# A change to a kernel

A Trainium2 kernel in Tile. Each change is traced through the code before it is run; then its result is given, and at the end why.

## The inputs

From the reference program:

~~~python
D_MODEL = 1024
BATCH = 1
SEQ = 256
DEPTH = 2
DEC_BATCH = 1
DEC_SEQ = 32
PAST_LEN = 512
CHUNK = 64
N_MIXERS = 2
N_A_LAYERS = (DEPTH + 1) // 2
N_B_LAYERS = DEPTH // 2
LRU_WIDTH = D_MODEL
LRU_HEADS = 8
LRU_BLOCK = LRU_WIDTH // LRU_HEADS
LRU_CONV_WIDTH = 4
LRU_C = 8.0
CF_CONV_WIDTH = 31
PEER_HEADS = 8
PEER_NKEYS = 128
PEER_NEXPERTS = PEER_NKEYS * PEER_NKEYS
PEER_DK = 256
PEER_TOPK = 16
PEER_BLOCK = 256
EPS = 1e-6
kernel_name = "hybrid_rglru_conformer_peer_stream"
_first_inputs = setup_inputs
_narrow_inputs = setup_inputs
~~~

The reference program's inputs, by name, type and shape:

~~~text
x_prompt: float32 [1, 256, 1024]
x_sample: float32 [1, 32, 1024]
c_prompt: float32 [1, 1024]
c_sample: float32 [1, 1024]
state_lru_h: float32 [1, 1, 1024]
state_lru_conv: float32 [1, 1, 3, 1024]
state_dwconv: float32 [1, 1, 30, 1024]
ada_w: float32 [2, 1024, 6144]
ada_b: float32 [2, 6144]
norm_mix: float32 [2, 1024]
norm_ffn: float32 [2, 1024]
norm_final: float32 [1024]
lru_w_in: float32 [1, 1024, 2048]
lru_b_in: float32 [1, 2048]
lru_conv_w: float32 [1, 4, 1024]
lru_conv_b: float32 [1, 1024]
lru_gate_a_w: float32 [1, 8, 128, 128]
lru_gate_a_b: float32 [1, 1024]
lru_gate_x_w: float32 [1, 8, 128, 128]
lru_gate_x_b: float32 [1, 1024]
lru_lambda: float32 [1, 1024]
lru_w_out: float32 [1, 1024, 1024]
lru_b_out: float32 [1, 1024]
cf_w_pw1: float32 [1, 1024, 2048]
cf_b_pw1: float32 [1, 2048]
cf_dw_w: float32 [1, 31, 1024]
cf_dw_b: float32 [1, 1024]
cf_ln_g: float32 [1, 1024]
cf_ln_b: float32 [1, 1024]
cf_w_pw2: float32 [1, 1024, 1024]
cf_b_pw2: float32 [1, 1024]
peer_w_q: float32 [2, 1024, 2048]
peer_k1: float32 [2, 128, 128]
peer_k2: float32 [2, 128, 128]
peer_u: float32 [2, 16384, 1024]
peer_v: float32 [2, 16384, 1024]
~~~

## The kernel

This version passes the check below. Parts that the changes do not touch are left out, as marked.

~~~python
import math
from contextlib import ExitStack
import concourse.bass as bass
import concourse.tile as tile
from concourse import mybir
from concourse.masks import make_identity
from concourse._compat import with_exitstack
F32 = mybir.dt.float32
F32R = mybir.dt.float32r
I32 = mybir.dt.int32
U32 = mybir.dt.uint32
AF = mybir.ActivationFunctionType
# ... lines 13 to 16 left out
P = 128
# ... lines 18 to 22 left out
NE = 16384
# ... lines 24 to 26 left out
ET = NE // P
# ... lines 28 to 34 left out
BIG = ET * NP
NB = 2
@with_exitstack
def trunk_kernel(ctx: ExitStack, tc: tile.TileContext, I: dict, O: list):
# ... lines 39 to 41 left out
    const = ctx.enter_context(tc.tile_pool(name="const", bufs=1))
    bigp = ctx.enter_context(tc.tile_pool(name="bigp", bufs=1))
    strm = ctx.enter_context(tc.tile_pool(name="strm", bufs=2))
    work = ctx.enter_context(tc.tile_pool(name="work", bufs=2))
    psA = ctx.enter_context(tc.tile_pool(name="psA", bufs=4, space=PSUM))
    psB = ctx.enter_context(tc.tile_pool(name="psB", bufs=4, space=PSUM))
    drp = ctx.enter_context(tc.tile_pool(name="drp", bufs=1, space=DRAM))
# ... lines 49 to 70 left out
    G.iota(iota, [[1, P]], base=0, channel_multiplier=0, allow_small_or_imprecise_dtypes=True)
    offs = const.tile([P, TOPK], F32, name="offs")
    for i in range(TOPK):
        G.memset(offs[:, i:i + 1], float(OFF[i]))
    dmask = const.tile([P, 32], F32, name="dmask")
    V.tensor_tensor(dmask, ident[:, 0:32], ident[:, 32:64], op=ALU.add)
    V.tensor_tensor(dmask, dmask, ident[:, 64:96], op=ALU.add)
    V.tensor_tensor(dmask, dmask, ident[:, 96:128], op=ALU.add)
    vec_items = []
    vcol = {}
    def vec(name, ap, rows):
        vcol[name] = sum(r for _, _, r in vec_items)
        vec_items.append((name, ap, rows))
    def flat(name):
        ap = I[name]
        return ap.rearrange(" ".join("abcdef"[:len(ap.shape)]) + " -> (" + " ".join("abcdef"[:len(ap.shape)]) + ")")
    def fvec(name, lo=0, n=None, key=None):
        ap = flat(name)
        n = ap.shape[0] if n is None else n
        vec(key or name, ap[lo:lo + n].rearrange("(r p) -> r p", p=P), n // P)
    fvec("c_prompt")
    fvec("c_sample")
    fvec("norm_mix")
    fvec("ada_b")
    for n in ("lru_b_in", "lru_conv_w", "lru_conv_b", "lru_gate_a_b", "lru_gate_x_b", "lru_lambda", "lru_b_out",
              "state_lru_h", "state_lru_conv", "norm_ffn", "norm_final", "cf_b_pw1", "cf_dw_b", "cf_ln_g", "cf_ln_b",
              "cf_b_pw2"):
        fvec(n)
    nrows = sum(r for _, _, r in vec_items)
    nvt = -(-nrows // P)
    vecT = const.tile([P, nvt * P], F32, name="vecT")
    vec_rows = {}
    def load_vec(b, eng):
        rt = vec_rows[b] = scr[:, 2048 + b * P:2048 + (b + 1) * P]
        if nrows < (b + 1) * P:
            V.memset(rt, 0.0)
        r0 = 0
        for name, ap, rows in vec_items:
            lo, hi = max(r0, b * P), min(r0 + rows, (b + 1) * P)
            if lo < hi:
                eng.dma_start(rt[lo - b * P:hi - b * P], ap[lo - r0:hi - r0])
            r0 += rows
    def finish_vec(b):
        pt = bank()
        TE.transpose(pt[:, :P], vec_rows[b], ident)
        V.tensor_copy(vecT[:, b * P:(b + 1) * P], pt[:, :P])
    def vc(name, j=0, n=1):
        return vecT[:, vcol[name] + j:vcol[name] + j + n]
    GRP = ((0, 0, NP), (1, NP, T))
    def v8(off, w=T):
# ... lines 121 to 131 stand in the diff
            self.ops, self.pos, self.last, self.step, self.group = ops, 0, None, -1, group
    items = []
    threads = []
    budget = {"V": 0.0, "S": 0.0, "G": 0.0}
    CAP = {"V": 2.6, "S": 2.6, "G": 2.0}
    rate = {"next": 0}
    def run_threads(n):
        started = {}
        for th in list(threads):
            if th.group is not None:
                k = started.get(th.group[0], 0)
                if k >= th.group[1]:
                    continue
                started[th.group[0]] = k + 1
            while th.pos < len(th.ops):
                op = th.ops[th.pos]
                eng, cost, fn = op[:3]
                if eng == "R":
                    if n < rate["next"]:
                        break
                    rate["next"] = max(rate["next"], n) + cost
                    th.pos += 1
                    continue
                if eng == "C":
                    if not fn():
                        break
                    th.pos += 1
                    continue
                hop = op[3] if len(op) > 3 else (0 if eng == th.last or th.last is None else 1)
                if n < th.step + hop:
                    break
                if eng in budget:
                    if budget[eng] < min(cost, CAP[eng]):
                        break
                    budget[eng] -= cost
                else:
                    for e in budget:
                        budget[e] += cost
                fn()
                th.last, th.step = eng, n
                th.pos += 1
            if th.pos == len(th.ops):
                threads.remove(th)
                if th.group is not None:
                    started[th.group[0]] -= 1
    def drain_threads():
        while threads:
            for e in budget:
                budget[e] = 1e9
            run_threads(drain_threads.n)
            drain_threads.n += 8
        for e in budget:
            budget[e] = 0.0
        rate["next"] = 0
    drain_threads.n = 1 << 30
    def run_stream():
        N = len(items)
        rings, first = {}, {}
        for k, main in enumerate(items):
# ... lines 191 to 199 stand in the diff
            it = items[k]
            f = getattr(it, what)
            if f is not None:
# ... lines 203 to 225 stand in the diff
            if not 0 <= n < N:
                continue
            stage(n, "pe")
            it = items[n]
            for e, u in zip("VSG", it.use):
                budget[e] = min(CAP[e], budget[e] + it.tpe + sum(x.tpe for x in it.extra) - u)
# ... lines 232 to 238 stand in the diff
    def mm3(ps, w, a, n):
        k = 0
        for wi, ais in ((0, (0, 1)), (1, (0,))):
            for c in range(C):
                for ai in ais:
# ... lines 244 to 256 stand in the diff
                    nc.sync.dma_start(r3[32 * q:32 * q + 32],
                                      col[q * 256:(q + 1) * 256].rearrange("(b d) f -> d b f", d=32))
            else:
                nc.sync.dma_start(r3, col.rearrange("(c p) f -> p c f", p=P))
        def split():
            st["w"] = split_w(st["raw"], pool)
# ... lines 263 to 270 stand in the diff
    ring_pos = {}
    def ada_unit(l, u, ring, pre=None, now=False):
        st = {}
        out = []
        for k in range(C):
            pos = ring_pos[ring[0]] = ring_pos.get(ring[0], -1) + 1
            def load(k=k, pos=pos):
                st[k] = bview(ring[1] + pos % ring[2] * 1024, 1024)
                nc.sync.dma_start(st[k], I["ada_w"][l, k * P:(k + 1) * P, u * D:(u + 1) * D])
            def pe(k=k):
                if k == 0:
                    st["ps"] = bank(True)
                for j in range(2):
                    g = k % 2 * 2 + j
                    TE.matmul(st["ps"][32 * g:32 * g + 32, :], scT[:, k, :], st[k][:, j * 512:(j + 1) * 512],
                              start=(k < 2), stop=(k >= C - 2))
            out.append(Item(load, pe, tpe=0.5, ring=(ring[0], ring[2]), pre=pre if k == 0 else None))
        def tr(m):
            def f():
                TE.transpose(st["ps"][:, m * P:(m + 1) * P], st["row", m % 2], ident)
            return f
        def cp(m):
            def f():
                row = st["row", m % 2] = work.tile([P, P], F32, tag="vrow", name="arow")
                S.copy(row, st["ps"][:, m * P:(m + 1) * P])
            return f
        def fin():
            src = st["ps"].rearrange("p (m r h w) -> p r h m w", m=4, r=2, h=2)
            b = vc("ada_b", l * 48 + u * 8, 8).rearrange("p (h m) -> p h m", h=2)
            for g in range(2):
                dst = adaT[l][:, g, u * 8:(u + 1) * 8].rearrange("p (h m) -> p h m", h=2)
                V.tensor_tensor(dst, src[:, 0, :, :, g], b, op=ALU.add)
                V.tensor_tensor(dst, src[:, 1, :, :, g], dst, op=ALU.add)
        def post():
            if now:
                for m in range(4):
                    cp(m)()
                    tr(m)()
                fin()
            else:
                threads.append(Thread([("S", 0.2, cp(0)), ("S", 0.2, cp(1)), ("P", 0.15, tr(0)), ("P", 0.15, tr(1)),
                                       ("S", 0.2, cp(2)), ("S", 0.2, cp(3)), ("P", 0.15, tr(2)), ("P", 0.15, tr(3)),
                                       ("V", 0.4, fin)]))
        out[-1].post = post
        return out
    def ada(l, g, which, c):
        return adaT[l][:, g, which * 8 + c:which * 8 + c + 1]
    def ada8(l, g, which):
        return adaT[l][:, g, which * 8:which * 8 + 8]
    def sq_mm(ps, src8, sq8, c):
# ... lines 321 to 330 left out
        ps = bank()
# ... lines 332 to 335 left out
    def mod_scale(l, gname, sc):
        for g, lo, hi in GRP:
            V.scalar_tensor_tensor(modA[:, g], ada8(l, g, sc), 1.0, vc(gname, l * C, C), op0=ALU.add, op1=ALU.mult)
    def sample_mod(l, x8, r, out8, sh, lo=NP):
        bc = [P, C, NS]
        o = out8[:, :, lo:lo + NS]
# ... lines 342 to 344 left out
    def split_hi(src8, c, lo=0, hi=T):
        S.copy(rnd8[0][:, c, lo:hi], src8[:, c, lo:hi])
    def split_lo(src8, c, lo=0, hi=T):
        V.tensor_tensor(rnd8[1][:, c, lo:hi], src8[:, c, lo:hi], rnd8[0][:, c, lo:hi].bitcast(F32), op=ALU.subtract)
# ... lines 349 to 361 left out
    def to_blocks(fn, dst8, src8, c, lo, hi):
        q, bh = c // 2, c % 2
        for b4 in range(4):
            i0 = slice(32 * b4, 32 * b4 + 32)
            fn(dst8[32 * q:32 * q + 32, 4 * bh + b4, lo:hi], src8[i0, c, lo:hi], b4, i0)
    shp = const.tile([P, 2, C], F32, name="shp")
    def residual(l, x8, tmp8, xm8, ps, c, which, bname, stat):
        for g, lo, hi in GRP:
            V.tensor_scalar(tmp8[:, c, lo:hi], ps[:, lo:hi], vc(bname, c), ada(l, g, which, c),
# ... lines 371 to 406 left out
    eidx = work.tile([P, NS], U32, name="eidx", bufs=1)
    gsel = work.tile([P, NS], F32, name="gsel", bufs=1)
    zs = work.tile([P, NS], F32, name="zs", bufs=1)
    smx = work.tile([P, 2 * HEADS + 2], F32, name="smx", bufs=1)
    gz = big.rearrange("p (i t) -> p i t", t=NP)
    HK = HEADS * TOPK
    def peer_items(l, st, x8, sq8, hT8, hp8, rep8, ada_list):
# ... lines 414 to 417 left out
        def keys():
            kr = [scr[:, 3072 + i * P:3072 + (i + 1) * P] for i in range(2)]
            pt = {}
            def load():
                for i, n in enumerate(("peer_k1", "peer_k2")):
                    nc.sync.dma_start(kr[i], I[n][l])
# ... lines 424 to 427 left out
            return Thread([("D", 0, load), ("P", 0.2, tr, 4),
                           ("V", 0.3, lambda: V.tensor_copy(kT.rearrange("p n k -> p (n k)"), pt[0][:, :2 * P]))])
        st["keys"] = keys
        def begin():
# ... lines 432 to 436 left out
            def lo(b):
# ... lines 438 to 443 left out
            staggered((0, scale), (1, hi), (2, lo))
# ... lines 445 to 486 left out
        def wq_post(h, half):
            def post(ps):
                k = 2 * h + half
                q = scr[:, 1152 + half * T:1152 + (half + 1) * T]
                sc = scr[:, 1728 + half * 256:1728 + half * 256 + 256].rearrange("p (a k) -> p a k", a=2)
                S.copy(q, ps[:, :T])
                def scores():
                    pt = st["sc", k] = bank()
                    for tt in range(2):
                        TE.matmul(pt[:, tt * P:(tt + 1) * P], q[:, tt * P:(tt + 1) * P], kT[:, half],
                                  start=True, stop=True)
                    if k == 0:
                        st["ss"] = bank(True)
                    j = h // 2
                    o = (half * 2 + h % 2) * P
                    TE.matmul(st["ss"][32 * j:32 * j + 32, o:o + P], q[:, NP:T], kT[:, half], start=True, stop=True)
                def ev():
                    S.copy(sc.rearrange("p a k -> p (a k)"), st.pop(("sc", k))[:, :2 * P])
                def top():
                    top16(*[(vals[half][:, tt * HEADS + h], idxs[half][:, tt * HEADS + h], sc[:, tt])
                            for tt in range(2)])
                ops = [("P", 0.7, scores), ("S", 0.35, ev), ("V", 1.4, top)]
                if k == 15:
                    ops += [("S", 0.5, lambda: S.copy(ssc.rearrange("p i h k -> p (i h k)"), st.pop("ss")))]
                    for i in range(2):
                        ops.append(("V", 1.4, lambda i=i: top16(
                            *[(vals[i][:, 2 * HEADS + hl], idxs[i][:, 2 * HEADS + hl], ssc[:, i, hl])
                              for hl in range(2)])))
                    ops.append(("V", 0, start_select))
                threads.append(Thread(ops))
            return post
        def select_ops():
# ... lines 519 to 608 left out
            def ev(tt):
                def f():
                    pt = st.pop(("slot", tt))
# ... lines 612 to 624 left out
        def gate_ops(g):
# ... lines 626 to 650 left out
            def ev():
# ... lines 652 to 656 left out
                if nz < ET:
# ... lines 658 to 671 left out
        def z_item(i):
            s = {}
            def load():
                s["raw"] = raw_tile()
                r3 = s["raw"].rearrange("p (e d) -> p e d", e=4)
                rows = U[l, i * P:(i + 1) * P]
                for q in range(4):
                    nc.sync.dma_start(r3[32 * q:32 * q + 32],
                                      rows[:, q * 256:(q + 1) * 256].rearrange("(eb ee) d -> ee eb d", eb=4))
            def prep():
                s["ut"] = strm.tile([P, 1024], F32, tag="ut", name="ut", bufs=2)
                V.transpose(s["ut"].rearrange("p (b e n) -> p e b n", b=8, e=4),
                            s["raw"].rearrange("p (e b n) -> p e b n", e=4, b=8))
            def split():
                pool_lo = lo_on_pool(i)
                it.use = (1.5, 1.3, 2.4) if pool_lo else (2.6, 1.3, 0)
                s["w"] = split_w(s["ut"], pool_lo)
# ... lines 689 to 692 left out
            def post():
                ps = st["zb"].rearrange("p (i t) -> p i t", i=2)
                nt = st["nt"]
                dst = gz[:, i - 1:i + 1, :]
                if nt < NP:
                    S.activation(dst[:, :, nt:], ps[:, :, nt:], AF.Gelu_apprx_tanh)
                if nt:
                    S.activation(ps[:, :, :nt], ps[:, :, :nt], AF.Gelu_apprx_tanh)
                    V.tensor_tensor(dst[:, :, :nt], ps[:, :, :nt], dst[:, :, :nt], op=ALU.mult)
                st["nz"] = i + 1
            it = Item(load, pe, prep=prep, split=split, post=post if i % 2 else None, tpe=2.9)
            return it
        hs_v = scr[:, 2 * D:3 * D]
        lz = scr[:, 2 * D:3 * D].rearrange("p (s t) -> p s t", s=NS)
        fin = {}
        def s_up(s):
            gt = scr[:, (s % 2) * D:(s % 2 + 1) * D]
            def ga():
                if s == 0:
                    nc.sync.dma_start(hs_v, hsave)
                G.indirect_dma_start(out=gt, out_offset=None, in_=Uf,
                                     in_offset=bass.IndirectOffsetOnAxis(ap=eidx[:, s:s + 1], axis=0))
            def dot():
                V.scalar_tensor_tensor(gt, gt, 1.0, hs_v, op0=ALU.mult, op1=ALU.mult, accum_out=zs[:, s:s + 1])
            ops = [("R", 1.6, None), ("G", 0.1, ga), ("V", 1.3, dot, 2)]
            if s == NS - 1:
                def act():
                    S.activation(zs, zs, AF.Gelu_apprx_tanh)
                def mid():
                    V.tensor_tensor(zs, zs, gsel, op=ALU.mult)
                    V.tensor_tensor(lz, dmask.unsqueeze(1).to_broadcast([P, NS, NS]),
                                    zs.unsqueeze(2).to_broadcast([P, NS, NS]), op=ALU.mult)
                    for j in range(NS):
                        threads.append(Thread(s_down(j), group=("down%d" % l, 2)))
                ops += [("S", 0.2, act, 2), ("V", 1.4, mid, 2)]
            return ops
        def s_down(s):
            gt = scr[:, (s % 2) * D:(s % 2 + 1) * D]
            def ga():
                G.indirect_dma_start(out=gt, out_offset=None, in_=Vf,
                                     in_offset=bass.IndirectOffsetOnAxis(ap=eidx[:, s:s + 1], axis=0))
            def mm():
                if s == 0:
                    st["sps"] = bank()
                for half in range(2):
                    g = 2 * (s % 2) + half
                    TE.matmul(st["sps"][32 * g:32 * g + 32, :], lz[:, s], gt[:, half * 512:(half + 1) * 512],
                              start=(s < 2), stop=(s >= NS - 2))
            ops = [("R", 1.6, None), ("G", 0.1, ga), ("P", 0.9, mm, 3)]
            if s == NS - 1:
                ops += fin["sample"]
            return ops
        acc = [[None, None], [None, None]]
        wsp = {}
# ... lines 747 to 753 stand in the diff
                    assert st["nt"] == NP
                if i % 2 == 0 and i:
                    split_gz()
                s["w"] = split_w(s["raw"])
            def split_gz():
                o = (i // 2 % 4) * 2 * NP
                w = wsp[i // 2] = [r[:, o:o + 2 * NP] for r in rnd]
                src = gz[:, i:i + 2, :].rearrange("p i t -> p (i t)")
                S.copy(w[0], src)
                V.tensor_tensor(w[1], src, w[0].bitcast(F32), op=ALU.subtract)
            def pe():
                if i == 0:
                    for tt in range(2):
                        for half in range(2):
                            acc[tt][half] = bank(True)
                w = wsp[i // 2]
                order = [(b, aa, tt) for b, aa in ((0, (0, 1)), (1, (0,))) for tt in range(2)]
                if i == ET - 1:
                    order.sort(key=lambda o: o[2])
                for b, aa, tt in order:
                    if True:
                        c0 = (i % 2) * NP + tt * P
                        for a in aa:
# ... lines 777 to 783 stand in the diff
            z = z_item(i)
            if i == 0:
                z.pre = begin
            out.append(z)
            if 1 <= i <= HEADS:
                for half in range(2):
                    out.append(dense_item(I["peer_w_q"][l], 2 * i - 2 + half, wq_post(i - 1, half), perm=True,
                                          pool=True))
            elif i:
# ... lines 793 to 800 stand in the diff
        sq, r = scr[:, 0:C * NS].rearrange("p (c t) -> p c t", c=C), scr[:, C * NS:(C + 1) * NS]
        def ev():
            S.copy(tm, st["sps"])
        def tr():
            s["pt"] = bank()
            for c in range(4):
                TE.transpose(s["pt"][:, c * P:(c + 1) * P], tm[:, c * P:(c + 1) * P], ident)
        def up():
            red = scr[:, 3328:3328 + 256].rearrange("p (c h t) -> p c h t", c=4, h=2)
            src = s["pt"].rearrange("p (c b h t) -> p c b h t", c=4, b=2, h=2)
            V.tensor_copy(red, src[:, :, 0])
            V.tensor_tensor(red, red, src[:, :, 1], op=ALU.add)
            for k in range(C):
                V.scalar_tensor_tensor(x8[:, k, NP:T], red[:, k % 4, k // 4], ada(l, 1, 5, k), x8[:, k, NP:T],
                                       op0=ALU.mult, op1=ALU.add)
        def mm():
            s["ps"] = bank()
            for c in range(C):
                TE.matmul(s["ps"][:, :NS], ones, sq[:, c, :], start=(c == 0), stop=(c == C - 1))
        return [("S", 0.5, ev), ("P", 0.6, tr), ("V", 1.5, up),
                ("S", 0.4, lambda: S.activation(sq, x8[:, :, NP:T], AF.Square)), ("P", 0.6, mm),
                ("S", 0.3, lambda: S.activation(r, s["ps"][:, :NS], AF.Sqrt, bias=eps)),
                ("V", 0.3, lambda: V.reciprocal(r, r)), ("X", 0, lambda: done(r), 0)]
    tst = const.tile([P, 8], F32, name="tst")
    def rows_of(col8, dst, o=512):
        s = {}
        def diag(h):
            def f():
                s["d"] = scr[:, o:o + 512]
                for c in range(4):
                    V.tensor_scalar(s["d"][:, c * P:(c + 1) * P], ident, col8[:, 4 * h + c:4 * h + c + 1], None,
                                    op0=ALU.mult)
            return f
        def mm(h):
            def f():
                s["ps"] = bank()
                TE.matmul(s["ps"], ones, s["d"], start=True, stop=True)
            return f
        def ev(h):
            return lambda: S.activation(dst[:, h * 512:(h + 1) * 512], s["ps"], AF.Copy, scale=float(D))
        return [op for h in range(2) for op in (("V", 0.9, diag(h)), ("P", 0.9, mm(h)), ("S", 0.5, ev(h)))]
    def token_rows(x8, xt):
        s = {}
        def tr(tt, h):
            def f():
                s["ps"] = bank()
                for c in range(4):
                    TE.transpose(s["ps"][:, c * P:(c + 1) * P], x8[:, 4 * h + c, tt * P:(tt + 1) * P], ident)
            return f
        def ev(tt, h):
# ... lines 851 to 866 left out
    def with_ada(its, units):
        for k, it in enumerate(its):
            n = 2 if 3 <= k < 10 else 1
            it.extra = units[:n]
            del units[:n]
        for it in its[2 * C:]:
            it.post_first = True
# ... lines 874 to 945 left out
    def rec_post(c):
        def post(ps):
            S.activation(XP[:, c, PO:PO + NP], ps[:, :NP], AF.Identity, bias=vc("lru_b_in", C + c))
            S.activation(XP[:, c, SO:SO + NS], ps[:, NP:T], AF.Identity, bias=vc("lru_b_in", C + c))
            def conv():
                for lo, hi, o0 in ((0, NP, PO), (NP, T, SO)):
                    n = hi - lo
                    V.tensor_scalar(XC[:, c, lo:hi], XP[:, c, o0 - 3:o0 - 3 + n], vc("lru_conv_w", c),
                                    vc("lru_conv_b", c), op0=ALU.mult, op1=ALU.add)
                    for k in range(1, 4):
                        V.scalar_tensor_tensor(XC[:, c, lo:hi], XP[:, c, o0 - 3 + k:o0 - 3 + k + n],
                                               vc("lru_conv_w", k * C + c), XC[:, c, lo:hi], op0=ALU.mult, op1=ALU.add)
            s = {}
            def gates():
                for n in range(2):
                    s[n] = bank()
                    TE.matmul(s[n][:, :T], GW[:, n, c], XC[:, c, :], start=True, stop=True)
            def sig():
                for n, dst, b in ((0, RA, "lru_gate_a_b"), (1, IB, "lru_gate_x_b")):
                    S.activation(dst[:, c, :], s[n][:, :T], AF.Sigmoid, bias=vc(b, c))
                S.activation(ML[:, c, :], RA[:, c, :], AF.Tanh, scale=sp[:, 4, c:c + 1])
            def ib():
                G.tensor_tensor(IB[:, c, :], IB[:, c, :], XC[:, c, :], op=ALU.mult)
                if c == C - 1:
                    lru_tail()
            threads.append(Thread([("V", 1.8, conv), ("P", 1.0, gates), ("S", 1.2, sig), ("G", 0.9, ib)]))
        return post
# ... lines 973 to 987 left out
                                 ALU.mult, ALU.add)
        vops = [("V", 0.75, lambda c=c: v1(c), 0) for c in range(C)]
        sops = [("S", 0.33, lambda c=c: ex(c), 0) for c in range(C)]
        for c in range(C):
            sops += [("C", 0, lambda c=c: n["v1"] >= min(C, c // 4 * 4 + 4)), ("S", 0.33, lambda c=c: sq(c), 0)]
            vops += [("C", 0, lambda c=c: n["sq"] > c), ("V", 0.95, lambda c=c: v2(c), 0)]
        threads.append(Thread(sops))
        threads.append(Thread(vops))
    def gate_post(c):
        def post(ps):
            S.activation(GATE[:, c, :], ps[:, :T], AF.Identity, bias=vc("lru_b_in", c))
        return post
    def pre_wout():
        drain_threads()
        mod_scale(0, "norm_ffn", 4)
        threads.append(stp0["keys"]())
        staggered((0, lambda c: S.activation(GATE[:, c, :], GATE[:, c, :], AF.Gelu_apprx_tanh)),
                  (0, lambda c: V.tensor_tensor(hT8[:, c, :], ML[:, c, :], GATE[:, c, :], op=ALU.mult)),
                  (1, lambda c: split_hi(hT8, c)), (2, lambda c: split_lo(hT8, c)))
    def state0():
        so = scr[:, 3400:3464]
        V.tensor_copy(so[:, 0:8], ML[:, :, NP - 1])
        V.tensor_copy(so[:, 8:16], ML[:, :, T - 1])
        V.tensor_copy(so[:, 16:40].rearrange("p (k c) -> p c k", k=3), XP[:, :, PO + NP - 3:PO + NP])
        V.tensor_copy(so[:, 40:64].rearrange("p (k c) -> p c k", k=3), XP[:, :, SO + NS - 3:SO + NS])
        rows_out(so, 64, [(0, 8, rp(h_p)), (8, 16, rp(h_s)), (16, 40, rp(cv_p)), (40, 64, rp(cv_s))])
    y_p, y_s, h_p, cv_p, dw_p, h_s, cv_s, dw_s = O
    def rp(ap):
        d = " ".join("abcd"[:len(ap.shape)])
        return ap.rearrange(d + " -> (" + d + ")").rearrange("(r p) -> r p", p=P)
    load_vec(0, nc.scalar)
    finish_vec(0)
    x_in()
    def pre_ada0():
        start0()
    stp0, stp1 = {}, {}
    ra, rb, rc = ("ada0", 11056, 6), ("ada1", 0, 4), ("ada2", 60 * NP, 6)
    a00 = ada_unit(0, 0, ra, pre=pre_ada0, now=True) + ada_unit(0, 1, ra, now=True)
    a00[6].pre = x_T
    a00[12].pre = lru_consts
    items += a00
    a01 = [it for u in (2, 4, 3) for it in ada_unit(0, u, rb)]
    d = []
    for c in range(C):
        d.append(dense_item(w_in, C + c, rec_post(c),
                            pre=(lambda: norm0(hT8)) if c == 0 else None))
    for c in range(C):
        d.append(dense_item(w_in, c, gate_post(c)))
    for c in range(C):
        d.append(dense_item(w_out, c, (lambda c: lambda ps: residual(0, x8, sq8, hp8, ps, c, 2, "lru_b_out", stp0))(c),
# ... lines 1038 to 1043 stand in the diff
    pre_b = it0[0].pre
    def pre_peer0():
        drain_threads()
        pre_b()
    it0[0].pre = pre_peer0
    BY_V, BY_SHIFT = (0, 1, 2, 7), (3, 4, 5, 6)
    o = 0
    DWW = bview(o, 4 * 1024).rearrange("p (c q j m) -> p c q j m", c=4, q=4, j=8); o += 4096
    SW = 30 + NP + 30 + NS
    GLU = v8(o, SW); o += C * SW
    x8b = v8(o); o += C * T
    tms = bview(o, 512); o += 512
    TMB = bview(o, 2 * D).rearrange("p (a d) -> p a d", a=2)
    RTS = bview(o, 5 * P)
    SH = bview(o, 16 * SW).rearrange("p (c q t) -> p c q t", c=4, q=4); o += 16 * SW
    XTO = o
    XTB = bview(o, 2 * D).rearrange("p (a d) -> p a d", a=2); o += 2 * D
    G2R = bview(o, D); o += D
    hs8 = v8(o, NS); o += C * NS
    rd = ("ada3", o, 4); o += 4096
    assert o <= HP
    D8 = v8(XT0)
    DPO, DSO = 30, 30 + NP + 30
    OW = SW - 30
    wv = scr[:, 3072:3072 + 2 * P].rearrange("p (b r) -> p b r", b=2)
    TAPS = scr[:, 3584:3584 + 4 * CW]
    CA = [scr[:, 640 + i * 320:640 + i * 320 + OW] for i in range(2)]
    CG, CT = scr[:, 3072:3072 + OW], [bview(XTO + i * 320, OW) for i in range(9)]
    CM, CD, CV = (scr[:, 1536 + (i + 1) * T:1536 + (i + 2) * T] for i in range(3))
    dw = I["cf_dw_w"][0]
    def tap(c, k):
        i = k * 3 + c if c < 3 else 3 * CW + k
        return TAPS[:, i:i + 1]
    def conv_loads():
        V.memset(RTS[:, :2 * P], 0.0)
        for b in range(2):
            for sh in range(4):
                n = 8 if sh < 3 else 7
                nc.sync.dma_start(RTS[:16 * n, b * P + 32 * sh:b * P + 32 * sh + 32],
                                  dw[sh::4, b * 512:(b + 1) * 512].rearrange("j (r m) -> j r m", m=32))
        nc.sync.dma_start(RTS[:3 * CW, 2 * P:3 * P], dw[:, :3 * P].rearrange("k (c p) -> k c p", p=P))
        nc.sync.dma_start(RTS[3 * CW:4 * CW, 2 * P:3 * P], dw[:, 7 * P:])
        for b in range(2):
            nc.sync.dma_start(RTS[:120, (3 + b) * P:(4 + b) * P],
                              I["state_dwconv"][0, 0, 15 * b:15 * b + 15].rearrange("k (c p) -> (k c) p", p=P))
    def conv_consts():
        ops = []
        s = {}
        def tr():
# ... lines 1093 to 1114 left out
    vs = len(it0) - ET
# ... lines 1116 to 1121 left out
    def at_v(its, i, fn):
        it = its[len(its) - ET + i]
        it.pre = chain(it.pre, fn)
# ... lines 1125 to 1169 left out
    def gt_post(c):
        def post(ps):
            S.activation(scr[:, (c % 2) * T:(c % 2 + 1) * T], ps[:, :T], AF.Sigmoid, bias=vc("cf_b_pw1", C + c))
        return post
    def val_post(c):
        def post(ps):
            sg = scr[:, (c % 2) * T:(c % 2 + 1) * T]
            V.scalar_tensor_tensor(GLU[:, c, DPO:DPO + NP], ps[:, :NP], vc("cf_b_pw1", c), sg[:, :NP],
                                   op0=ALU.add, op1=ALU.mult)
            V.scalar_tensor_tensor(GLU[:, c, DSO:DSO + NS], ps[:, NP:T], vc("cf_b_pw1", c), sg[:, NP:T],
                                   op0=ALU.add, op1=ALU.mult)
            if c in BY_V:
                conv_vector(c)
            elif c % 2 == 0:
                conv_shift(c - 1)
        return post
    def conv_vector(c):
        last = c == C - 1
        own = 21 if last else CW
        def some(k0, k1):
            def f():
# ... lines 1191 to 1198 left out
                if k1 == own:
# ... lines 1200 to 1202 left out
                    for lo, hi, o0 in ((0, NP, 0), (NP, T, DSO - 30)):
                        V.tensor_tensor(D8[:, c, lo:hi], CA[0][:, o0:o0 + hi - lo], CA[1][:, o0:o0 + hi - lo],
# ... lines 1205 to 1219 left out
        threads.append(Thread(ops, group=("conv", 1)))
# ... lines 1221 to 1250 left out
            def mean():
                if n == 1:
                    st1["m4"] = bank(True)
                TE.matmul(st1["m4"][:, :T], ones, D8[:, c, :], start=(n == 1), stop=(n == 4))
            ops = [("P", 0.3, mean)]
            if n == 4:
                ops.append(("S", 0.4, lambda: S.activation(CM, st1["m4"][:, :T], AF.Copy, scale=2.0)))
                ops.append(("X", 0, lambda: [moments(k) for k in done[:4]], 0))
                st1["m"] = True
            threads.append(Thread(ops))
        else:
            moments(c)
    def moments(c):
        def sub():
            V.tensor_tensor(D8[:, c, :], D8[:, c, :], CM, op=ALU.subtract)
        def sq():
            S.activation(sq8[:, c, :], D8[:, c, :], AF.Square)
        def mm():
            n = st1["n"] = st1.get("n", 0) + 1
            if n == 1:
                st1["s1"], st1["s2"] = bank(True), bank(True)
            TE.matmul(st1["s1"][:, :T], ones, D8[:, c, :], start=(n == 1), stop=(n == C))
            TE.matmul(st1["s2"][:, :T], ones, sq8[:, c, :], start=(n == 1), stop=(n == C))
        threads.append(Thread([("V", 0.4, sub), ("S", 0.4, sq), ("P", 0.5, mm)]))
    def pre_pw2():
        drain_threads()
        assert st1["n"] == C
        mod_scale(1, "norm_ffn", 4)
        threads.append(Thread([("P", 0, state1, 3)]))
        threads.append(stp1["keys"]())
        r = scr[:, 1536:1536 + T]
        S.copy(CD, st1["s1"][:, :T])
        S.activation(CV, st1["s1"][:, :T], AF.Square)
        V.tensor_tensor(CV, st1["s2"][:, :T], CV, op=ALU.subtract)
        S.activation(r, CV, AF.Sqrt, bias=eps)
        for c in range(C):
            (V, G)[c % 2].tensor_tensor(D8[:, c, :], D8[:, c, :], CD, op=ALU.subtract)
        V.reciprocal(r, r)
        staggered((0, lambda c: V.tensor_tensor(D8[:, c, :], D8[:, c, :], r, op=ALU.mult)),
                  (1, lambda c: S.activation(hT8[:, c, :], D8[:, c, :], AF.Silu, bias=vc("cf_ln_b", c),
                                             scale=vc("cf_ln_g", c))),
                  (2, lambda c: split_hi(hT8, c)), (3, lambda c: split_lo(hT8, c)))
    a2 = [it for u in (2, 4, 3) for it in ada_unit(1, u, rd)]
    d = []
    for n, c in enumerate((0, 1, 3, 4, 2, 5, 6, 7)):
        d.append(dense_item(I["cf_w_pw1"][0], C + c, gt_post(c), pre=pre_pw1 if n == 0 else None, pool=True))
        d.append(dense_item(I["cf_w_pw1"][0], c, val_post(c), pool=True))
    for c in range(C):
        d.append(dense_item(I["cf_w_pw2"][0], c,
# ... lines 1300 to 1305 stand in the diff
            for b in range(2):
                so = scr[:, 3400:3520]
                V.tensor_copy(so.rearrange("p (k c) -> p c k", c=C), GLU[:, :, o0 + 15 * b:o0 + 15 * b + 15])
                rows_out(so, 120, [(0, 120, dst[0, 0, 15 * b:15 * b + 15].rearrange("k (c p) -> (k c) p", p=P))])
    it1, acc1, fin1 = peer_items(1, stp1, x8b, sq8, hT8, hp8, rep8, ada_unit(1, 5, ("ada4", 60 * NP, 6)))
    pre_c = it1[0].pre
    def pre_peer1():
        drain_threads()
        pre_c()
    it1[0].pre = pre_peer1
    o = 0
    x8c = v8(o); o += C * T
    XTC = bview(o, 2 * D).rearrange("p (a d) -> p a d", a=2); o += 2 * D
    TMC = bview(o, 2 * D).rearrange("p (a d) -> p a d", a=2); o += 2 * D
    G2C = bview(o, D); o += D
    NFR = bview(o, D); o += D
    tmc = bview(o, 512); o += 512
    ys8 = v8(o, NS); o += C * NS
    yo = bview(o, D); o += D
    def side1(r):
        def norm():
            bc = [P, C, NS]
            V.tensor_tensor(ys8, x8c[:, :, NP:T], r.unsqueeze(1).to_broadcast(bc), op=ALU.mult)
            V.tensor_tensor(ys8, ys8, vc("norm_final", 0, C).unsqueeze(2).to_broadcast(bc), op=ALU.mult)
        s = {}
        ops = [("V", 0.9, norm)]
        for h in range(2):
            def tr(h=h):
                s["ps"] = bank()
                for c in range(4):
                    TE.transpose(s["ps"][:NS, c * P:(c + 1) * P], ys8[:, 4 * h + c, :], ident)
            def ev(h=h):
                S.copy(yo[:NS, h * 512:(h + 1) * 512], s["ps"][:NS])
                if h:
                    nc.sync.dma_start(y_s[0], yo[:NS])
            ops += [("P", 0.5, tr), ("S", 0.5, ev)]
        threads.append(Thread(rows_of(ada8(1, 0, 5), G2C) + token_rows(x8c, XTC)))
        threads.append(Thread(ops + rows_of(vc("norm_final", 0, C), NFR, 1024)))
    fin1["sample"] = sample_out(1, stp1, x8c, tmc, side1)
    at_v(it1, 64, lambda: x_back(x8c))
    items += it1
    run_stream()
    drain_threads()
    rs = prompt_out(acc1, XTC, TMC, G2C)
    for tt, hs in HALF:
        V.scalar_tensor_tensor(TMC[:, tt, hs], XTC[:, tt, hs], rs[:, tt:tt + 1], NFR[:, hs], op0=ALU.mult, op1=ALU.mult)
        nc.sync.dma_start(y_p[0, tt * P:(tt + 1) * P, hs], TMC[:, tt, hs])
_INS = ['x_prompt', 'x_sample', 'c_prompt', 'c_sample', 'state_lru_h', 'state_lru_conv', 'state_dwconv', 'ada_w', 'ada_b',
        'norm_mix', 'norm_ffn', 'norm_final', 'lru_w_in', 'lru_b_in', 'lru_conv_w', 'lru_conv_b', 'lru_gate_a_w',
        'lru_gate_a_b', 'lru_gate_x_w', 'lru_gate_x_b', 'lru_lambda', 'lru_w_out', 'lru_b_out', 'cf_w_pw1', 'cf_b_pw1',
# ... lines 1356 to 1378 left out
~~~

## The check

Each version is built for the chip and then run in the instruction-level simulator with its race detector on. The run must end, and the outputs must be finite and agree with the reference within bounds. A version can fail by a data race, a semaphore race, a deadlock, NaN or inf, wrong values, a read of memory that it has not written, or a refusal by the build. The simulator fills memory that was never written with NaN and refuses most reads of bytes that still belong to an earlier tile. Tile gives a tile its slot at its first write; tiles of one tag take their slots in the order in which the code first writes them, while other ready work may be reordered; a deadlock over slots is found when the kernel is built.

## Change 1, to the kernel above

~~~diff
--- before.py
+++ after.py
@@ -121,11 +121,12 @@
         return bview(off, C * w).rearrange("p (c t) -> p c t", c=C)
     class Item:
         def __init__(self, load, pe, prep=None, split=None, post=None, pre=None, tpe=2.9, use=(0, 0, 0),
-                     ring=("raw", 3)):
+                     ring=("raw", 2)):
             self.load, self.pe, self.prep, self.split, self.post, self.pre = load, pe, prep, split, post, pre
             self.tpe, self.use = tpe, use
             self.ring = ring
             self.extra = []
+            self.free = False
             self.post_first = False
     class Thread:
         def __init__(self, ops, group=None):
@@ -191,9 +192,16 @@
             for it in [main] + main.extra:
                 rings.setdefault(it.ring, []).append(it)
                 first.setdefault(it.ring, k)
+        held = {r: [] for r in rings}
         def load_next(ring):
             if rings[ring]:
-                rings[ring].pop(0).load()
+                held[ring].append(rings[ring].pop(0))
+                held[ring][-1].load()
+        def free(it):
+            it.free = True
+            while held[it.ring] and held[it.ring][0].free:
+                held[it.ring].pop(0)
+                load_next(it.ring)
         def stage(k, what):
             if not 0 <= k < N:
                 return
@@ -203,23 +211,23 @@
                 f()
             last = "prep" if it.prep is not None else "split" if it.split is not None else "pe"
             if what == last:
-                load_next(it.ring)
+                free(it)
             for e in it.extra:
                 f = getattr(e, what)
                 if f is not None:
                     f()
                 if what == "pe":
-                    load_next(e.ring)
-        for n in range(-4, N + 1):
+                    free(e)
+        for n in range(-5, N + 1):
             for r, k in first.items():
-                if n == max(k - 6, -4):
+                if n == max(k - 6, -5):
                     for _ in range(r[1]):
                         load_next(r)
             early = 0 <= n - 1 < N and items[n - 1].post_first
             if early:
                 stage(n - 1, "post")
-            stage(n + 2, "prep")
-            stage(n + 1, "split")
+            stage(n + 3, "prep")
+            stage(n + 2, "split")
             if not early:
                 stage(n - 1, "post")
             stage(n, "pre")
@@ -232,7 +240,7 @@
             run_threads(n)
     def split_w(src, pool_lo=False):
         hi = strm.tile([P, 1024], F32R, tag="hi", name="hi", bufs=3)
-        lo = strm.tile([P, 1024], F32R, tag="lo", name="lo", bufs=2)
+        lo = strm.tile([P, 1024], F32R, tag="lo", name="lo", bufs=3)
         S.copy(hi, src)
         (G if pool_lo else V).tensor_tensor(lo, src, hi.bitcast(F32), op=ALU.subtract)
         return hi, lo
@@ -244,13 +252,16 @@
                     TE.matmul(ps, w[wi][:, c * P:(c + 1) * P], a[ai][:, c, :n], start=(k == 0), stop=(k == 3 * C - 1))
                     k += 1
     rnd8 = [r.rearrange("p (c t) -> p c t", c=C) for r in rnd]
-    def raw_tile():
-        return strm.tile([P, 1024], F32, tag="raw", name="raw", bufs=3)
+    def raw_tile(it=None):
+        return strm.tile([P, 1024], F32, tag=it.ring[0] if it else "raw", name="raw", bufs=2)
+    def alternate(its, part):
+        for it in its[1::2]:
+            it.ring = ("ut", 2, part)
     def dense_item(w_ap, fc, post, pre=None, perm=False, pool=False):
         st = {}
         col = w_ap[:, fc * P:(fc + 1) * P]
         def load():
-            st["raw"] = raw_tile()
+            st["raw"] = raw_tile(st["it"])
             r3 = st["raw"].rearrange("p (c f) -> p c f", c=C)
             if perm:
                 for q in range(4):
@@ -263,8 +274,9 @@
         def pe():
             st["ps"] = bank()
             mm3(st["ps"][:, :T], st["w"], rnd8, T)
-        return Item(load, pe, split=split, post=lambda: post(st["ps"]), pre=pre, tpe=3.2,
-                    use=(0, 1.3, 2.4) if pool else (1.2, 1.3, 0))
+        it = st["it"] = Item(load, pe, split=split, post=lambda: post(st["ps"]), pre=pre, tpe=3.2,
+                             use=(0, 1.3, 2.4) if pool else (1.2, 1.3, 0))
+        return it
     scT = const.tile([P, C, 32], F32, name="scT")
     V.memset(scT, 0.0)
     adaT = [const.tile([P, 2, 48], F32, name=f"adaT{l}") for l in range(2)]
@@ -747,7 +759,7 @@
         def v_item(i):
             s = {}
             def load():
-                s["raw"] = raw_tile()
+                s["raw"] = raw_tile(s["it"])
                 nc.sync.dma_start(s["raw"], VV[l, i * P:(i + 1) * P])
             def split():
                 if i == 0:
@@ -777,7 +789,8 @@
                             for half in range(2):
                                 TE.matmul(acc[tt][half], w[a][:, c0:c0 + P], s["w"][b][:, half * 512:(half + 1) * 512],
                                           start=(i == 0 and a == 0 and b == 0), stop=(i == ET - 1 and b == 1))
-            return Item(load, pe, split=split, pre=split_gz if i == 0 else None, tpe=2.72, use=(1.5, 1.3, 0))
+            it = s["it"] = Item(load, pe, split=split, pre=split_gz if i == 0 else None, tpe=2.72, use=(1.5, 1.3, 0))
+            return it
         out = []
         ada_list = list(ada_list)
         for i in range(ET):
@@ -793,8 +806,9 @@
                 z.extra = ada_list[:1 + i % 2]
                 del ada_list[:1 + i % 2]
         assert not ada_list
-        for i in range(ET):
-            out.append(v_item(i))
+        vs = [v_item(i) for i in range(ET)]
+        alternate(vs[8:], (l, 1))
+        out += vs
         return out, acc, fin
     def sample_out(l, st, x8, tm, done):
         s = {}
@@ -1038,6 +1052,7 @@
                             pre=pre_wout if c == 0 else None))
     d[2 * C + 1].pre = state0
     with_ada(d, a01)
+    alternate(d[:16], (0, 0))
     items += d
     a1 = ada_unit(0, 5, rc) + [it for u in range(2) for it in ada_unit(1, u, rc)]
     it0, acc0, fin0 = peer_items(0, stp0, x8, sq8, hT8, hp8, rep8, a1)
@@ -1300,6 +1315,7 @@
                             (lambda c: lambda ps: residual(1, x8b, sq8, hp8, ps, c, 2, "cf_b_pw2", stp1))(c),
                             pre=pre_pw2 if c == 0 else None))
     with_ada(d, a2)
+    alternate(d[:16], (1, 0))
     items += d
     def state1():
         for o0, dst in ((DPO + NP - 30, dw_p), (DSO + NS - 30, dw_s)):
~~~

### Trace

1. The hunks, in order.
- `Item`: default ring `("raw", 3)` becomes `("raw", 2)`; new flag `free`.
- `run_stream`: `held` lists; `free(it)` replaces `load_next`; the loop starts at -5; `prep` moves to n+3, `split` to n+2.
- `split_w`: tag `lo` goes from 2 to 3 slots.
- `raw_tile(it)`: tag is `it.ring[0]`, 2 slots; `alternate` puts odd items on ring `("ut", 2, part)`, the tag of the `z_item` prep tile.
- `dense_item` and `v_item` pass their item to `raw_tile`.
- `alternate(vs[8:], (l, 1))`, `alternate(d[:16], (0, 0))`, `alternate(d[:16], (1, 0))`.

2. Space. `raw` loses 4096 bytes per partition and `lo` gains 4096. The `ut` loads are `[P, 1024]` F32, the shape the tag already has. Net growth is zero.

3. Tags `hi` and `lo`. At step n, `split(n+2)` is written before `pe(n)`, so the tiles of items n, n+1, n+2 are live: three, against `bufs=3` for both. The slot for n+2 is that of n-1, read last by `pe(n-1)` in step n-1. This fits exactly.

4. Ring `raw`. Do z items and dense items free out of order? In the PEER list, indices are z0=0, z1=1, d=2, d=3, z2=4. A z item frees at `prep` (step k-3), a dense item at `split` (step k-2).
- z0 frees at -3 and loads d2; z1 frees at -2 and loads d3.
- d2 splits at 0, loading z2(4). At step 1, `prep(4)` marks z2 free, but `held[ring][0]` is d3, not yet free.
- `split(3)` follows in the same step, pops both, and loads d5 and d6.

Each load is written before its reader: z2 was loaded at step 0 and prepped at step 1. At most two tiles are held, and each load comes after the readers of the slot's last tenant. The `while held[it.ring] and held[it.ring][0].free` line closes this.

5. First layer, ring `("ut", 2, (0, 0))`. `a00` has 16 items, so d[1] is item 17 and its two loads start at n = 11. No earlier `ut` tile exists. d[15] is item 31, split at step 29. z0 is item 40, prepped at step 37. The slots are free by then.

6. From z to v items. Let B be the index of v0. z127 is prepped at B-4 and split at B-3, which is the last read of a prep `ut` tile. `vs[8:][1::2]` starts at v9, so the loads come at B+9-6 = B+3. They follow B-3.

Live `ut` tiles among z items: at step n, `prep(n+3)` is written before `split(n+2)`, two tiles, as before.

7. From v127 of layer 0 to the second `d`. Ring `("ut", 2, (0, 1))` ends with v125 and v127; ring `("ut", 2, (1, 0))` is a separate key on the same two slots. The lines between `vs = len(it0) - ET` and `items += d` are partly left out. The printed ones add no item between `it0` and `d`. Let D be the index of d[0], so v127 = D-1 and v125 = D-3.
- v123 splits at D-7 and its `free` loads v127. v125 and v127 now hold both slots.
- `first` for the new ring is D+1, so `n == max(k - 6, -5)` fires at D-5, at the top of the step. It loads d[1] and d[3] on tag `ut`.
- `split(v125)` is written later in step D-5; `split(v127)` comes at step D-3.

Four `ut` tiles are open in written order on two slots. d[1] needs v125's slot, d[3] needs v127's. Tile gives a slot at the first write, so these two DMAs are deferred until those splits finish. Does either split depend on them?

8. The dependencies of those splits.
- `split(v125)` needs its raw tile (loaded at D-9), a `hi`/`lo` slot from `pe(v122)`, and the earlier `split_gz` work. None of it uses d[1].
- `split(v127)` needs v127's load, written at D-7, ahead of d[1] in tag order, and `pe(v124)`.
- `split(v126)` uses ring `raw`: v122 splits at D-8 and loads v126, also earlier.
- d[0] on `raw` is loaded when v124 frees, at D-6, before the deferred loads.

So every load the two splits need precedes step D-5. Later `nc.sync` DMAs, such as d[2] at D-4 and the `ada3` loads for `rd`, are needed by neither split. `split(d[1])` at D-1 needs `hi` from `pe(v126)`, whose chain is v items only. No cycle over slots forms; the loads run late.

9. `split_gz` into `rnd`. It is called in `split(i)` for even i, at step i-2, with `o = (i // 2 % 4) * 2 * NP`. For i = 8 the offset is 0, last read by `pe(1)`, written at step 1, before step 6. For i = 126 the offset is 3·512, last read by `pe(119)`. Three regions are live out of four.

The first trips touch the z phase. `split(v2)` is at step B, and i = 0 runs as `pre` at B. `split(v1)` at B-1 skips `split_gz`, since i is odd. The z matmul lines that read `rnd` are left out; the last z `pe` is at B-1, so the overwrite at B follows it in written order.

Is `gz[:, 2:4]` final at B? Its z `post` ran long before, and `split(v0)` at B-2 asserts `st["nt"] == NP`, so the gates are multiplied in by then too. For i = 126, `post(z127)` is at step B, far ahead of B+124.

10. `assert st["nt"] == NP` sits in `split(v0)`, now at B-2 instead of B-1, and before `run_threads(B-2)`. The gate threads that advance `nt` are left out. They start only after item 25, and `run_threads` budgets are unchanged by the diff. One step less is a small cut, though the printed lines do not give the margin.

11. `prep` and `split` now run a step further ahead of `pre`. They touch only weight tiles in `strm`, and `it.use` is set in `split` before it is read at step n. `lo_on_pool(i)` picks V or G, both legal on SBUF operands. Extras have no `prep` or `split`, and `free(e)` at `pe` runs in ring order, as the old `load_next` did. The start at -5: `max(0 - 6, -5)` still fires for `ada0`; `raw` first appears at item 16 and starts at n = 10.

12. Second PEER. d[15] of layer 1 splits at D+13; z0 is at D+24, prepped at D+21. The last ring `(1, 1)` has no successor, and `load_next` stops on the empty list.

13. Weighing. No fault is certain on the printed lines. The riskiest new access is the pair of `ut` loads at D-5, which oversubscribe the tag. It closes because `load_next` wrote v125's and v127's loads earlier in tag order and their splits need nothing behind them. If a load that those splits need were held behind the deferred DMAs, a build-time deadlock would be the first failure; the `nt` assert is second. The forecast is a pass.

Verdict before the run: it passes the check (chance of passing: 66 in 100).

### Result

The version passed the check.

## Why change 1 passed

A near version deadlocked:

~~~text
DeadlockException: Deadlock detected!
Tile raw_1488 (needed by I-1489, InstDMACopy from kernel.py::683) is waiting for a slot of tag 'raw' (without tag= or offset=, a tile's tag is its name) of pool 'strm' (bufs=2); all of that tag's slots are held by raw_1390, raw_1438.
Tile ut_1486 (needed by I-1487, InstStreamTranspose from kernel.py::687) is waiting for a slot of tag 'ut' (without tag= or offset=, a tile's tag is its name) of pool 'strm' (bufs=2); all of that tag's slots are held by raw_1063, raw_974.
If the tiles on a line above must be live at the same time, raise bufs= for their tag or give some of them another tag.
  line 1383, in kernel: with _tile.TileContext(nc) as tc:
~~~

From that version to this one (the hunks that bear on the fault; 4 others are left out):

~~~diff
--- before.py
+++ after.py
@@ -247,7 +255,7 @@
     def raw_tile(it=None):
         return strm.tile([P, 1024], F32, tag=it.ring[0] if it else "raw", name="raw", bufs=2)
-    def alternate(its):
+    def alternate(its, part):
         for it in its[1::2]:
-            it.ring = ("ut", 2)
+            it.ring = ("ut", 2, part)
     def dense_item(w_ap, fc, post, pre=None, perm=False, pool=False):
         st = {}
@@ -800,5 +808,5 @@
         assert not ada_list
         vs = [v_item(i) for i in range(ET)]
-        alternate(vs[8:])
+        alternate(vs[8:], (l, 1))
         out += vs
         return out, acc, fin
@@ -1045,5 +1053,5 @@
     d[2 * C + 1].pre = state0
     with_ada(d, a01)
-    alternate(d[:16])
+    alternate(d[:16], (0, 0))
     items += d
     a1 = ada_unit(0, 5, rc) + [it for u in range(2) for it in ada_unit(1, u, rc)]
@@ -1308,5 +1316,5 @@
                             pre=pre_pw2 if c == 0 else None))
     with_ada(d, a2)
-    alternate(d[:16])
+    alternate(d[:16], (1, 0))
     items += d
     def state1():
~~~

The weak point is tag `ut`, whose two slots now serve both the `prep` tiles of `z_item` and the alternated loads. The rule comes from the code and the message: a ring on tag `ut` loads its next item as soon as one frees, and that tile keeps its slot until its `split`.

In the near version `it.ring = ("ut", 2)` made one ring of all alternated items. The step numbers below assume the printed `run_stream` offsets. Items 29 and 31 (`d[13]`, `d[15]`) split at steps 27 and 29 and loaded v9 and v11, whose splits come at steps 191 and 193. The `prep` of z0 at step 37 found no slot, and v9's `split` needs a `hi` slot that lies behind the z items.

The message fits: `ut_1486`, an `InstStreamTranspose`, waits on tag `ut`, held by `raw_1063` and `raw_974`. These carry `name="raw"`, so they come from `raw_tile`; they are likely v11 and v9. The wait of `raw_1488` likely follows from it, but this is not shown: the hunks left out add eight lines ahead of `raw_tile`, so the two versions differ in more than `part`. The build stopped, so no program existed.

`it.ring = ("ut", 2, part)` ends each ring with its own stretch. Ring `(0, 0)` is empty after step 29. Ring `(0, 1)` starts through `n == max(k - 6, -5)` at step 187, after z127's `split` at 181. At the next handover four `ut` tiles overlap in written order, but the older two need nothing from the newer.

The trace in hindsight. Steps 5 and 6 decided it: ring `(0, 0)` ends before a z `prep` and ring `(0, 1)` starts after the last z `split`. The `part` key was not named as the guard.

Step 8, "Later `nc.sync` DMAs ... the `ada3` loads": the first four come at D-6, before the loads at D-5.

Step 9, "Three regions are live": two; at step 6 only the regions of i = 6 and i = 8 are.

Step 11, "They touch only weight tiles in `strm`": the `split` of `v_item` also calls `split_gz`, which reads `gz` and writes `rnd`, as step 9 traced.

Steps 7, 9 and 10 rested partly on left-out lines. The pass settles that the overlap at D-5 builds and that the `nt` assert holds. The chip: not run.

To carry over. When a prefetch ring borrows a pool tag that another stage also allocates from, list which items the ring loads after the last item of each stretch and at which step those tiles are released. A prefetched tile must not hold a slot across a phase that needs the tag first, unless `bufs=` leaves that phase enough slots.
